# A change to a kernel

A Trainium2 kernel in Tile. Each change is traced through the code before it is run; then its result is given, and at the end why.

## The inputs

From the reference program:

~~~python
D_MODEL = 1024
BATCH = 1
SEQ = 256
DEPTH = 2
MIX_WIDTH = D_MODEL
MLA_HEADS = 8
MLA_V = (MIX_WIDTH // 2) // MLA_HEADS
MLA_NOPE = 64
MLA_ROPE = 32
MLA_Q_LORA = D_MODEL // 4
MLA_KV_LORA = D_MODEL // 8
FOX_HEADS = 8
FOX_HEAD_DIM = (MIX_WIDTH // 2) // FOX_HEADS
FOX_W = FOX_HEADS * FOX_HEAD_DIM
IN_SPLITS = (MLA_Q_LORA, MLA_KV_LORA, MLA_ROPE, FOX_W, FOX_W, FOX_W, FOX_HEADS)
IN_COLS = sum(IN_SPLITS)
Q_BLOCK = 128
ROPE_THETA = 10000.0
D_FF = D_MODEL * 7 // 2
N_EXPERTS = 8
TOP_K = 2
EPS = 1e-6
kernel_name = "hybrid_mla_fox_adaln_moe_trunk"
_drawn_inputs = setup_inputs
def setup_inputs(seed: int = 0) -> dict:
    key = jax.random.key(seed)
    ks = jax.random.split(key, 24)
    L, LD, LM = DEPTH, (DEPTH + 1) // 2, DEPTH // 2
    D, F, E = D_MODEL, D_FF, N_EXPERTS
    def nrm(k, shape, scale):
        return jax.random.normal(k, shape, jnp.float32) * scale
    def gain(k, shape):
        return 1.0 + 0.05 * jax.random.normal(k, shape, jnp.float32)
    positions = (jnp.arange(SEQ, dtype=jnp.int32)[None, :]
                 + jax.random.randint(ks[2], (BATCH, 1), 0, 1024, dtype=jnp.int32))
    return {
        "x": nrm(ks[0], (BATCH, SEQ, D), 1.0),
        "c": nrm(ks[1], (BATCH, D), 1.0),
        "positions": positions,
        "ada_w": nrm(ks[3], (L, D, 6 * D), 0.5 * D ** -0.5),
        "ada_b": nrm(ks[4], (L, 6 * D), 0.02),
        "attn_norm_g": gain(ks[5], (L, D)),
        "w_in": nrm(ks[6], (L, D, IN_COLS), D ** -0.5),
        "q_norm_g": gain(ks[7], (L, MLA_Q_LORA)),
        "w_uq": nrm(ks[8], (L, MLA_Q_LORA, MLA_HEADS * (MLA_NOPE + MLA_ROPE)), MLA_Q_LORA ** -0.5),
        "kv_norm_g": gain(ks[9], (L, MLA_KV_LORA)),
        "w_ukv": nrm(ks[10], (L, MLA_KV_LORA, MLA_HEADS * (MLA_NOPE + MLA_V)), MLA_KV_LORA ** -0.5),
        "fox_forget_b": jax.random.uniform(ks[11], (L, FOX_HEADS), jnp.float32, 1.0, 4.0),
        "mla_out_g": gain(ks[12], (L, MLA_HEADS * MLA_V)),
        "fox_out_g": gain(ks[13], (L, FOX_W)),
        "w_o": nrm(ks[14], (L, MIX_WIDTH, D), MIX_WIDTH ** -0.5),
        "ffn_norm_g": gain(ks[15], (L, D)),
        "dense_w_gate": nrm(ks[16], (LD, D, F), D ** -0.5),
        "dense_w_up": nrm(ks[17], (LD, D, F), D ** -0.5),
        "dense_w_down": nrm(ks[18], (LD, F, D), F ** -0.5),
        "router_w": nrm(ks[19], (LM, D, E), D ** -0.5),
        "moe_w_gate": nrm(ks[20], (LM, E, D, F), D ** -0.5),
        "moe_w_up": nrm(ks[21], (LM, E, D, F), D ** -0.5),
        "moe_w_down": nrm(ks[22], (LM, E, F, D), F ** -0.5),
        "final_norm_g": gain(ks[23], (D,)),
    }
def setup_inputs(seed=0):
    import zlib
    import numpy as np
    out = dict(_drawn_inputs(seed))
    spreads = {}
    factors = {'q_norm_g': 5.492, 'mla_out_g': 2.803, 'fox_out_g': 3.305}
    for name, (base, spread) in spreads.items():
        noise = np.random.default_rng([zlib.crc32(name.encode()), seed]).standard_normal(out[name].shape)
        drawn = base * np.exp(spread * noise) if base else spread * noise
        out[name] = __import__('jax').numpy.asarray(drawn.astype(out[name].dtype))
    for name, factor in factors.items():
        out[name] = (out[name] * factor).astype(out[name].dtype)
    return out
~~~

## The kernel

This version passes the check below. Parts that the changes do not touch are left out, as marked.

~~~python
import math
from contextlib import ExitStack
import numpy as np
import concourse.bass as bass
import concourse.tile as tile
from concourse import mybir
from concourse.bass import ds
from concourse._compat import with_exitstack
F32 = mybir.dt.float32
F32R = mybir.dt.float32r
BF16 = mybir.dt.bfloat16
I32 = mybir.dt.int32
U32 = mybir.dt.uint32
AF = mybir.ActivationFunctionType
ALU = mybir.AluOpType
AX = mybir.AxisListType
P = 128
D = 1024
KD = D // P
S = 256
NB = S // P
H = 8
HD = 64
ROPE = 32
FF = 3584
NF = FF // P
E = 8
CH = 4
FC = FF // CH
NFC = FC // P
DEPTH = 2
EPS = 1e-6
MLA_SCALE = 96.0 ** -0.5
FOX_SCALE = 0.125
NEG = -1.0e30
CAP = P
V_ADAB, V_ATTN, V_FFN, V_QN, V_KVN, V_OUT, V_FB = 0, 48, 56, 64, 66, 67, 75
V_LAYER = 76
C_ID, C_TRI, C_ONES, C_MASK, C_IOTA, C_FREQ, C_PHASE, C_SIGN = 0, 128, 256, 384, 640, 768, 769, 770
C_ALL = 772
RAW = 2048
RAW_BUFS = 8
SPLIT = 1024
SPLIT_BUFS = 4
MORE_BUFS = 2
LAST = 3
TWO_PI = 2.0 * math.pi
ROUND = 12582912.0
PI_IN = 3.1415925
def _two_pi_parts():
    a = np.float32(6.28125)
    b = np.float32(np.floor((TWO_PI - float(a)) * 2.0 ** 21) / 2.0 ** 21)
    c = np.float32(TWO_PI - float(a) - float(b))
    return float(a), float(b), float(c)
class Stream:
    def __init__(self, nc, sources, pieces, raw_pool, split_pool, fold):
        self.nc, self.sources, self.pieces = nc, sources, pieces
        self.raw_pool, self.split_pool, self.fold = raw_pool, split_pool, fold
        self.left = [0] * len(sources)
        for u, *_ in pieces:
            self.left[u] += 1
        self.raw, self.pool_of, self.bufs = {}, {}, RAW_BUFS
        self.loaded = self.oldest = self.next_prep = 0
        self.prepped = self.given = self.released = 0
        self.ready, self.late = [], []
    def extend(self, pool):
        for i in range(MORE_BUFS):
            self.pool_of[self.loaded + i] = pool
        self.bufs += MORE_BUFS
        self.load()
    def load(self, most=None):
        while self.oldest < len(self.sources) and not self.left[self.oldest]:
            self.raw.pop(self.oldest)
            self.oldest += 1
        while self.loaded < min(self.oldest + (most or self.bufs), len(self.sources)):
            src, n = self.sources[self.loaded]
            pool = self.pool_of.setdefault(self.loaded, self.pool_of.get(self.loaded - self.bufs,
                                                                          self.raw_pool))
            t = pool.tile([P, RAW], F32, tag="raw", name=f"raw{self.loaded}")
            self.nc.sync.dma_start(t[:, :n], src)
            self.raw[self.loaded] = t
            self.loaded += 1
    def prep(self):
        u, o, n, what = self.pieces[self.next_prep]
        self.load()
        raw = self.raw[u][:, o:o + n]
        i = self.next_prep
        self.next_prep += 1
        self.left[u] -= 1
        if what is not None:
            done = self.fold(raw, *what)
            if done is not None:
                self.late.append([done, 6])
        else:
            hi = self.split_pool.tile([P, SPLIT], F32R, tag="whi", name=f"whi{i}")
            lo = self.split_pool.tile([P, SPLIT], F32R, tag="wlo", name=f"wlo{i}")
            self.nc.scalar.activation(hi[:, :n], raw, AF.Copy)
            self.nc.vector.tensor_sub(lo[:, :n], raw, hi[:, :n].bitcast(F32))
            self.ready.append((hi[:, :n], lo[:, :n]))
            self.prepped += 1
        self.load()
    def pump(self, most=None, need=0):
        n = 0
        while self.next_prep < len(self.pieces) and (most is None or n < most):
            if self.pieces[self.next_prep][3] is None:
                ahead = SPLIT_BUFS if self.prepped < self.given + need else SPLIT_BUFS - 1
                if self.prepped >= self.released + ahead:
                    break
            self.prep()
            n += 1
    def idle(self, most):
        self.released = self.given
        self.pump(most)
        self.settle()
    def settle(self, every=False):
        left = []
        for item in self.late:
            if every or item[1] <= 0:
                item[0]()
            else:
                item[1] -= 1
                left.append(item)
        self.late = left
    def get(self, n=1):
        self.settle()
        self.released = self.given
        self.pump(need=n)
        self.given += n
        got, self.ready = self.ready[:n], self.ready[n:]
        assert len(got) == n
        return got if n > 1 else got[0]
@with_exitstack
def trunk_kernel(ctx: ExitStack, tc: tile.TileContext, x, c, positions, w_early, w_moe, router_w,
                 vecs, ada_b, final_g, consts, out):
    nc = tc.nc
    keep = ctx.enter_context(tc.tile_pool(name="keep", bufs=1))
    raw_pool = ctx.enter_context(tc.tile_pool(name="raws", bufs=RAW_BUFS))
    split_pool = ctx.enter_context(tc.tile_pool(name="splits", bufs=SPLIT_BUFS))
    tiny = ctx.enter_context(tc.tile_pool(name="tiny", bufs=2))
    psum = ctx.enter_context(tc.tile_pool(name="psum", bufs=1, space=bass.MemoryType.PSUM))
    ctx.enter_context(tc.manual_schedule())
    def scratch(shape, dtype, name):
        return tiny.tile(shape, dtype, tag="w2", name=name, bufs=4)
    def bank(tag, shape, name):
        return psum.tile(shape, F32, tag=tag, name=name, bufs={"A": 4, "B": 2, "C": 2}[tag])
    c_sb = keep.tile([P, KD], F32, name="c_sb")
    cn = keep.tile([P, C_ALL], F32, name="cn")
    vc = keep.tile([P, DEPTH * V_LAYER], F32, name="vc")
    x_sb = keep.tile([P, NB, D], F32, name="x_sb")
    rw = keep.tile([P, KD * E + P - E], F32, name="rw")
    pos_i = keep.tile([P, S], I32, name="pos_i")
    mod = [keep.tile([P, 48], F32, name=f"mod{l}") for l in range(DEPTH)]
    rope_t = keep.tile([P, S], F32, name="rope_t")
    eps = keep.tile([P, 1], F32, name="eps")
    one = keep.tile([P, 1], F32, name="one")
    nc.sync.dma_start(c_sb, c)
    nc.sync.dma_start(pos_i[64:P], bass.AP(tensor=positions.tensor, offset=positions.offset,
                                           ap=[[0, 64], [1, S]]))
    nc.sync.dma_start(cn, consts)
    nc.gpsimd.memset(rw[:, KD * E:], 0.0)
    nc.vector.memset(eps, EPS)
    nc.vector.memset(one, 1.0)
    ident = cn[:, C_ID:C_ID + P]
    tri = cn[:, C_TRI:C_TRI + P]
    ones = cn[:, C_ONES:C_ONES + P]
    mask = cn[:, C_MASK:C_MASK + 2 * P]
    iota = cn[:, C_IOTA:C_IOTA + P]
    def vec(l, at, n):
        return vc[:, l * V_LAYER + at:l * V_LAYER + at + n]
    rows = {}
    def row(src, name, pool, at=0, n=D):
        t = pool.tile([P, n], F32, name=name)
        nc.gpsimd.dma_start(t, bass.AP(tensor=src.tensor, offset=src.offset + at, ap=[[0, P], [1, n]]))
        return t
    c_act = keep.tile([P, KD], F32, name="c_act")
    nc.scalar.activation(c_act, c_sb, AF.Silu)
    fold_bank = ["B"]
    accs = {}
    def fold(w, l, section, k):
        if k == 0:
            accs[l, section] = tiny.tile([P, D], F32, name="acc")
            nc.vector.tensor_scalar(accs[l, section], w, c_act[:, 0:1], None, ALU.mult)
            return None
        acc = accs[l, section]
        nc.vector.scalar_tensor_tensor(acc, w, c_act[:, k:k + 1], acc, ALU.mult, ALU.add)
        if k < KD - 1:
            return None
        def done():
            if section in (2, 5):
                for hf in range(2):
                    ps = bank(fold_bank[0], [P, 512], "ps_fold")
                    g = rows[l, section][:, hf * 512:hf * 512 + 512]
                    nc.tensor.matmul(ps, ones, acc[:, hf * 512:hf * 512 + 512], start=True, stop=True)
                    nc.vector.tensor_add(g, g, ps)
            else:
                ps = bank(fold_bank[0], [P, P + KD], "ps_fold")
                for j in range(KD):
                    nc.tensor.matmul(ps[:, j:j + P], acc[:, j * P:(j + 1) * P], ones,
                                     start=True, stop=True)
                nc.vector.tensor_add(mod[l][:, section * KD:section * KD + KD], ps[:, 0:KD],
                                     vec(l, V_ADAB + section * KD, KD))
        return done
    sources, pieces = [], []
    def unit(src, parts):
        n = sum(size_of(y) for y in parts)
        sources.append((bass.AP(tensor=src[0].tensor, offset=src[0].offset + src[1], ap=[[n, P], [1, n]]), n))
        o = 0
        for y in parts:
            place[y] = (len(sources) - 1, o)
            o += size_of(y)
        return P * n
    place = {}
    order = early_order()
    at = 0
    for parts in early_units():
        at += unit((w_early, at), parts)
    at = {}
    o = 0
    for e in range(E):
        for ch in range(CH):
            for parts in moe_units(e, ch):
                at[parts[0]] = (w_moe, o, parts)
                o += P * sum(size_of(y) for y in parts)
    for y in moe_order():
        if y in at:
            unit(at[y][:2], at[y][2])
        order.append(y)
    for y in order:
        pieces.append((*place[y], size_of(y), y[1:] if y[0] == "ada" else None))
    ws = Stream(nc, sources, pieces, raw_pool, split_pool, fold)
    def mm3(out_, lh, ll, rh, rl, start, stop):
        nc.tensor.matmul(out_, lh, rh, start=start, stop=False)
        nc.tensor.matmul(out_, lh, rl, start=False, stop=False)
        nc.tensor.matmul(out_, ll, rh, start=False, stop=stop)
    def square_sum(src, dst):
        j = scratch([P, 512], BF16, "junk")
        nc.scalar.activation(j, src, AF.Square, accum_out=dst)
    def row_r(ss, n, name):
        r = tiny.tile([P, 1], F32, name="r_" + name, bufs=4)
        part = eps
        for i in range(ss.shape[1] - 1):
            m = tiny.tile([P, 1], F32, name="rs_m", bufs=4)
            nc.vector.scalar_tensor_tensor(m, ss[:, i:i + 1], 1.0 / n, part, ALU.mult, ALU.add)
            part = m
        nc.scalar.activation(r, ss[:, -1:], AF.Ln, scale=1.0 / n, bias=part)
        nc.scalar.activation(r, r, AF.Exp, scale=-0.5)
        return r
    def row_diag(ss, n, name):
        r = row_r(ss, n, name)
        dg = tiny.tile([P, P], F32, name="diag", bufs=4)
        nc.vector.tensor_scalar(dg, ident, r, None, ALU.mult)
        return r, dg
    def turned(src, b, dg, ps):
        for kk in range(len(ps)):
            for j in range(2):
                k = 2 * kk + j
                nc.tensor.matmul(ps[kk][:, j, b * P:(b + 1) * P], src[:, b, k * P:(k + 1) * P], dg,
                                 start=True, stop=True)
    def turned_x():
        ps = [bank(tag, [P, 2, S], "ps_nt") for tag in "BBCC"]
        for b in range(NB):
            ss = tiny.tile([P, 2], F32, name="ss", bufs=4)
            for hf in range(2):
                square_sum(x_sb[:, b, hf * 512:hf * 512 + 512], ss[:, hf:hf + 1])
            turned(x_sb, b, row_diag(ss, D, "x")[1], ps)
        return ps
    def scale_of(l, at_g, section, pool, name):
        a = pool.tile([P, KD], F32, name=name)
        nc.vector.scalar_tensor_tensor(a, mod[l][:, section * 8:section * 8 + 8], 1.0,
                                       vec(l, at_g, KD), ALU.add, ALU.mult)
        return a
    def split(hi, lo, src):
        nc.scalar.activation(hi, src, AF.Copy)
        nc.vector.tensor_sub(lo, src, hi.bitcast(F32))
    def modulated_T(l, at_g, sc, sh, ps, put):
        a = scale_of(l, at_g, sc, tiny, "a_col")
        n = len(ps)
        def made(kk):
            hf = scratch([P, 2, S], F32, "hf")
            for j in range(2):
                k = 2 * kk + j
                shift = mod[l][:, sh * KD + k:sh * KD + k + 1]
                if kk % 2:
                    nc.scalar.activation(hf[:, j], ps[kk][:, j], AF.Identity, scale=a[:, k:k + 1], bias=shift)
                else:
                    nc.vector.tensor_scalar(hf[:, j], ps[kk][:, j], a[:, k:k + 1], shift, ALU.mult, ALU.add)
            return hf
        hf = [made(0), made(1)]
        for kk in range(n):
            if kk + 2 < n:
                hf.append(made(kk + 2))
            put(kk, hf[kk])
        return a
    def split_T(hi, lo):
        return lambda kk, hf: split(hi[:, 2 * kk:2 * kk + 2], lo[:, 2 * kk:2 * kk + 2], hf)
    def close(l, section, acc, parts, n):
        ps = [bank(tag, [P, 2, S], "ps_nt") for tag in "BBCC"]
        ss = [tiny.tile([P, 2], F32, name="ss", bufs=4) for _ in range(NB)]
        rs = []
        for b in range(NB):
            for hf in range(2):
                for i in range(n):
                    if (b, hf, i) == (1, 1, n - 1):
                        turned(x_sb, 0, rs[0][1], ps)
                    parts(i, b, hf)
                c = slice(hf * 512, hf * 512 + 512)
                t = scratch([P, 512], F32, "gated")
                nc.vector.tensor_mul(t, acc[b][hf], rows[l, section][:, c])
                nc.vector.tensor_add(x_sb[:, b, c], x_sb[:, b, c], t)
                square_sum(x_sb[:, b, c], ss[b][:, hf:hf + 1])
            rs.append(row_diag(ss[b], D, "x"))
        turned(x_sb, 1, rs[1][1], ps)
        return ps, [r for r, _ in rs]
    def rope_table():
        ang = scratch([P, S], F32, "ang")
        kf = scratch([P, S], F32, "kf")
        h = slice(64, P)
        nc.vector.tensor_copy(ang[h], pos_i[h])
        nc.vector.tensor_scalar(ang[h], ang[h], cn[h, C_FREQ:C_FREQ + 1], None, ALU.mult)
        nc.vector.tensor_scalar(kf[h], ang[h], 1.0 / TWO_PI, ROUND, ALU.mult, ALU.add)
        nc.vector.tensor_scalar(kf[h], kf[h], -ROUND, None, ALU.add)
        for part in _two_pi_parts():
            nc.vector.scalar_tensor_tensor(ang[h], kf[h], -part, ang[h], ALU.mult, ALU.add)
        nc.vector.tensor_scalar(ang[h], ang[h], cn[h, C_PHASE:C_PHASE + 1], None, ALU.add)
        nc.vector.tensor_scalar(kf[h], ang[h], math.pi, -TWO_PI, ALU.is_gt, ALU.mult)
        nc.vector.tensor_add(ang[h], ang[h], kf[h])
        nc.vector.tensor_scalar(ang[h], ang[h], -PI_IN, PI_IN, ALU.max, ALU.min)
        nc.scalar.activation(rope_t[h], ang[h], AF.Sin, scale=cn[h, C_SIGN:C_SIGN + 1])
    def mixer(l, pool, ps_x):
        hT_hi = pool.tile([P, KD, S], F32R, tag="hi8", name="hT_hi")
        hT_lo = pool.tile([P, KD, S], F32R, tag="lo8", name="hT_lo")
        modulated_T(l, V_ATTN, 1, 0, ps_x, split_T(hT_hi, hT_lo))
        def project(ps, w):
            hi, lo = w
            hi = hi.rearrange("p (k m) -> p k m", k=KD)
            lo = lo.rearrange("p (k m) -> p k m", k=KD)
            for k in range(KD):
                mm3(ps, hi[:, k], lo[:, k], hT_hi[:, k], hT_lo[:, k], k == 0, k == KD - 1)
            after()
        aside = []
        def after():
            ws.idle(2)
            for steps in aside:
                next(steps, None)
        ps_q = bank("A", [P, 2, S], "ps_q")
        ps_k = bank("A", [P, 2, S], "ps_k")
        sq = pool.tile([P, 3, S], F32, tag="sq", name="sq", bufs=1)
        fq = pool.tile([P, H, S], F32, tag="q", name="fq")
        fk = pool.tile([P, H, S], F32, tag="k", name="fk")
# ... lines 350 to 352 left out
        rot = pool.tile([P, S], F32, name="rot")
        cq_hi = pool.tile([P, 3, S], F32R, name="cq_hi")
        cq_lo = pool.tile([P, 3, S], F32R, name="cq_lo")
        def forget():
            def head_rows(name):
                return pool.tile([P, 3 * P], F32, tag="pr", name=name, bufs=3)[0:8, 0:S]
# ... lines 359 to 376 left out
        def norm_low_rank():
# ... lines 378 to 383 left out
            r = pool.tile([P, 2, S], F32, name="r_lr")
# ... lines 385 to 388 left out
            cf = pool.tile([P, 3, S], F32, tag="sq", name="cf", bufs=1)
            for m in range(3):
                nc.vector.scalar_tensor_tensor(cf[:, m], ps_q[:, m] if m < 2 else ps_k[:, 0],
                                               vec(l, V_QN + m, 1), r[:, m // 2], ALU.mult, ALU.mult)
            yield
            split(cq_hi, cq_lo, cf)
        for m in range(2):
            project(ps_q[:, m], ws.get())
        nc.scalar.activation(sq[:, 0:2], ps_q, AF.Square)
        for m in range(2):
            project(ps_k[:, m], ws.get())
        nc.scalar.activation(sq[:, 2], ps_k[:, 0], AF.Square)
        aside += [forget(), norm_low_rank()]
        for dst in (fq, fk):
            for g in range(2):
                ps = bank("A", [P, 2, S], "ps_f")
                for m in range(2):
                    project(ps[:, m], ws.get())
                nc.vector.tensor_copy(dst[0:64, 4 * g:4 * g + 4:2], ps[0:64])
                nc.scalar.activation(dst[0:64, 4 * g + 1:4 * g + 4:2], ps[64:P], AF.Copy)
        v = [pool.tile([P, NB, 512], F32, name=f"v{g}") for g in range(2)]
        ps_v = [bank("A", [P, 512], "ps_v") for _ in range(NB)]
        for kk in range(4):
            hi, lo = ws.get()
            for j in range(2):
                kd = 2 * kk + j
# ... lines 415 to 422 left out
        def latent():
            nonlocal q, k
            q = pool.tile([P, H, S], F32, tag="q", name="q")
            k = pool.tile([P, H, S], F32, tag="k", name="k")
            nc.vector.tensor_copy(k[64:96], rot[64:96, None, :].to_broadcast([32, H, S]))
            for g in range(2):
                hi, lo = ws.get()
                hi = hi.rearrange("p (h k m) -> p h k m", h=4, k=2)
                lo = lo.rearrange("p (h k m) -> p h k m", h=4, k=2)
                for i in range(2):
# ... lines 433 to 442 left out
                    nc.vector.tensor_add(q[64:96, h0:h0 + 2], rq[64:96], rq[96:P])
            hi, lo = ws.get()
            hi = hi.rearrange("p (h m) -> p h m", h=H)
            lo = lo.rearrange("p (h m) -> p h m", h=H)
            for i in range(4):
# ... lines 448 to 450 left out
                if i % 2:
                    nc.vector.tensor_copy(k[0:64, 2 * i:2 * i + 2], ps[0:64])
                else:
                    nc.scalar.activation(k[0:64, 2 * i:2 * i + 2], ps[0:64], AF.Copy)
            for b in range(NB):
# ... lines 456 to 460 left out
        sums = pool.tile([P, 2, NB, H], F32, name="sums")
        heads = [(1, h) for h in range(H)] + [(0, h) for h in range(H)]
        prob, probT, o_ps = {}, {}, {}
        onT_hi = pool.tile([P, KD, S], F32R, tag="hi8", name="onT_hi")
        onT_lo = pool.tile([P, KD, S], F32R, tag="lo8", name="onT_lo")
        def score(g, h):
            qt, kt, n, sc = (fq, fk, 96, FOX_SCALE) if g else (q, k, 96, MLA_SCALE)
            ps = bank("A", [P, 3 * P], "ps_s")
            nc.tensor.matmul(ps[:, 0:P], qt[:n, h, 0:P], kt[:n, h, 0:P], start=True, stop=True)
            nc.tensor.matmul(ps[:, P:], qt[:n, h, P:S], kt[:n, h], start=True, stop=True)
            sm = pool.tile([P, 3 * P], F32, name="sm", bufs=2)
            mx = tiny.tile([P, NB], F32, name="mx", bufs=3)
            pr = pool.tile([P, 3 * P], F32, tag="pr", name="pr", bufs=3)
# ... lines 474 to 480 left out
        def turn(g, h):
            pr = prob.pop((g, h))
            ps = bank("B", [P, 3 * P], "ps_t")
            for i in range(3):
                nc.tensor.transpose(ps[:, i * P:(i + 1) * P], pr[:, i * P:(i + 1) * P], ident)
            pt = pool.tile([P, 3 * P], F32, name="pt", bufs=2)
            nc.scalar.activation(pt, ps, AF.Copy)
            probT[g, h] = pt
        def weigh(g, h):
            if h == 0:
                o_ps[g] = [bank("C", [P, 512], "ps_o") for _ in range(NB)]
            pt = probT.pop((g, h))
            d = slice(h * HD, min(h + 2, H) * HD)
            nc.tensor.matmul(o_ps[g][0][:, d], pt[:, 0:P], v[g][:, 0, d], start=True, stop=True)
            nc.tensor.matmul(o_ps[g][1][:, d], pt[:, P:2 * P], v[g][:, 0, d], start=True, stop=False)
            nc.tensor.matmul(o_ps[g][1][:, d], pt[:, 2 * P:], v[g][:, 1, d], start=False, stop=True)
        o_sb, o_dg = {}, {}
        def group_sums(g):
            rec = pool.tile([P, NB, H], F32, name="rec", bufs=2)
            nc.vector.reciprocal(rec, sums[:, g])
            o_sb[g] = pool.tile([P, NB, 512], F32, name="o_sb")
# ... lines 502 to 506 left out
            for b in range(NB):
                ss = tiny.tile([P, 1], F32, name="ss_o", bufs=4)
                square_sum(o_sb[g][:, b], ss)
                o_dg[g].append(row_diag(ss, 512, "o")[1])
        def group_T(g):
            ps = [bank("B", [P, 2, S], "ps_nt") for _ in range(2)]
            for b in range(NB):
                turned(o_sb[g], b, o_dg[g][b], ps)
            for kk in range(2):
                for j in range(2):
                    i = 4 * g + 2 * kk + j
                    gain = vec(l, V_OUT + i, 1)
                    nc.scalar.activation(onT_hi[:, i], ps[kk][:, j], AF.Copy, scale=gain)
                    nc.vector.scalar_tensor_tensor(onT_lo[:, i], ps[kk][:, j], gain,
                                                   onT_hi[:, i].bitcast(F32), ALU.mult, ALU.subtract)
        acc = []
        def out_part(kd, w, b, hf, start, stop):
            hi, lo = w
            t = slice(b * P, (b + 1) * P)
            c = slice(hf * 512, hf * 512 + 512)
            mm3(acc[b][hf], onT_hi[:, kd, t], onT_lo[:, kd, t], hi[:, c], lo[:, c], start, stop)
        def out_first(kd):
            if not acc:
                acc.extend([bank("A", [P, 512], "ps_w") for _ in range(2)] for _ in range(NB))
            w = ws.get()
            for b in range(NB):
                for hf in range(2):
                    out_part(kd, w, b, hf, kd == 4, False)
        n = len(heads)
        for i in range(n + 3):
            if i == H:
                latent()
            if i < n:
                score(*heads[i])
            else:
                out_first(4 + i - n)
            if 2 <= i < n + 2:
# ... lines 544 to 550 left out
            if 1 <= i < n:
                ws.idle(1)
        group_sums(0)
        out_first(7)
        group_T(0)
        out_first(0)
        last = ws.get(3)
        ws.settle(True)
        ws.pump(1, need=1)
        return close(l, 2, acc, lambda i, b, hf: out_part(1 + i, last[i], b, hf, False, i == 2), 3)
    def dense(l, pool, ps_x):
        hT_hi = pool.tile([P, KD, S], F32R, name="dT_hi")
        hT_lo = pool.tile([P, KD, S], F32R, name="dT_lo")
        modulated_T(l, V_FFN, 4, 3, ps_x, split_T(hT_hi, hT_lo))
        acc = [[bank("A", [P, 512], "ps_d") for _ in range(2)] for _ in range(NB)]
        fold_bank[0] = "C"
        gs = {}
        def down(j, w, b, hf):
            t = slice(b * P, (b + 1) * P)
            c = slice(hf * 512, hf * 512 + 512)
            mm3(acc[b][hf], gs[j][0][:, t], gs[j][1][:, t], w[0][:, c], w[1][:, c], j == 0, j == NF - 1)
        nc.scalar.preload_act_table_set("silu_and_others")
        for j in range(NF):
            ps = bank("B", [P, 2, S], "ps_gu")
            for i in range(2):
                hi, lo = ws.get()
                hi = hi.rearrange("p (k m) -> p k m", k=KD)
                lo = lo.rearrange("p (k m) -> p k m", k=KD)
                for k in range(KD):
                    mm3(ps[:, i], hi[:, k], lo[:, k], hT_hi[:, k], hT_lo[:, k], k == 0, k == KD - 1)
                ws.idle(2)
            if 0 < j < NF - LAST + 1:
                w = ws.get()
                for b in range(NB):
                    for hf in range(2):
                        down(j - 1, w, b, hf)
                ws.idle(2)
            s = pool.tile([P, S], F32, name="silu", bufs=2)
            nc.scalar.activation(s, ps[:, 0], AF.Silu)
            nc.vector.tensor_mul(s, s, ps[:, 1])
            g_hi = pool.tile([P, S], F32R, name="dg_hi", bufs=LAST + 1)
            g_lo = pool.tile([P, S], F32R, name="dg_lo", bufs=LAST + 1)
            split(g_hi, g_lo, s)
            gs[j] = (g_hi, g_lo)
        last = ws.get(LAST)
        ws.settle(True)
        ws.pump(1, need=1)
        nc.scalar.preload_act_table_set("natural_log_exp_and_others")
        fold_bank[0] = "B"
        return close(l, 5, acc, lambda i, b, hf: down(NF - LAST + i, last[i], b, hf), LAST)
    def experts(l, outer, ps_x, rs):
        a = scale_of(l, V_FFN, 4, outer, "a_moe")
        xn = [outer.tile([P, NB, D], BF16, name=f"xn{i}") for i in range(3)]
        ident16 = outer.tile([P, P], BF16, name="ident16")
        tri16 = outer.tile([P, P], BF16, name="tri16")
        ones16 = outer.tile([P, P], BF16, name="ones16")
        for dst, src in ((ident16, ident), (tri16, tri), (ones16, ones)):
            nc.gpsimd.tensor_copy(dst, src)
        posm = outer.tile([P, NB, E], F32, name="posm")
        gates = outer.tile([P, NB, E], F32, name="gates")
        most = outer.tile([P, 1], I32, name="most")
        def shift_col(k):
            return mod[l][:, 24 + k:25 + k]
        with tc.tile_pool(name="route", bufs=1) as pool:
            hT = pool.tile([P, KD, S], F32, name="rT")
            rest = [pool.tile([P, D], F32, name="rest", bufs=2) for _ in range(NB)]
            nc.scalar.activation(xn[0][:, 0], x_sb[:, 0], AF.Copy, scale=rs[0])
            for k in range(KD):
                if k % 4 < 2:
                    nc.vector.tensor_scalar(hT[:, k], ps_x[k // 2][:, k % 2], a[:, k:k + 1],
                                            shift_col(k), ALU.mult, ALU.add)
                else:
                    nc.scalar.activation(hT[:, k], ps_x[k // 2][:, k % 2], AF.Identity,
                                         scale=a[:, k:k + 1], bias=shift_col(k))
# ... lines 625 to 636 left out
            lg = pool.tile([P, NB, E], F32, name="lg")
            top = pool.tile([P, NB, E], F32, name="top")
            ix = pool.tile([P, NB, E], U32, name="ix")
            ixf = pool.tile([P, NB, 2], F32, name="ixf")
            w = pool.tile([P, 4, NB], F32, name="w")
            oh = pool.tile([P, 2, NB, E], F32, name="oh")
            sel = pool.tile([P, NB, E], BF16, name="sel")
# ... lines 644 to 669 left out
        with tc.tile_pool(name="moe", bufs=1) as pool:
            back, xe = {}, {}
            def gather(e):
                pk = pool.tile([P, NB, CAP], BF16, name="pick")
                for b in range(NB):
                    nc.vector.tensor_scalar(pk[:, b], iota, posm[:, b, e:e + 1], None, ALU.is_equal)
                hi = pool.tile([P, KD, CAP], F32R, name="xe_hi", bufs=2)
                lo = pool.tile([P, KD, CAP], F32R, name="xe_lo", bufs=2)
# ... lines 678 to 681 left out
                bt = pool.tile([P, S], F32R, name="back", bufs=2)
# ... lines 683 to 702 left out
            def wide(e, ps):
                xe_hi, xe_lo = xe[e]
                for k in range(KD):
                    hi, lo = ws.get()
                    n = FC // 2
                    for lh, w in ((xe_hi, hi), (xe_hi, lo), (xe_lo, hi)):
                        for hf in range(2):
                            nc.tensor.matmul(ps[hf][:, :n], lh[:, k], w[:, hf * n:(hf + 1) * n],
                                             start=(k == 0 and lh is xe_hi and w is hi),
                                             stop=(k == KD - 1 and lh is xe_lo))
                    yield k
            y_ps, y_sb = {}, {}
            def turn(pend):
                act = pend[2]
                g_hi = pool.tile([P, NFC, CAP], F32R, name="g_hi")
                g_lo = pool.tile([P, NFC, CAP], F32R, name="g_lo")
                for f0, f1 in ((0, 4), (4, NFC)):
                    ps = bank("B", [P, 4, P], "ps_gt")
                    for f in range(f0, f1):
                        nc.tensor.transpose(ps[:, f - f0], act[:, f * P:(f + 1) * P], ident)
                    split(g_hi[:, f0:f1], g_lo[:, f0:f1], ps[:, :f1 - f0])
                return (*pend, g_hi, g_lo)
            def down(pend):
# ... lines 726 to 728 left out
                for f in range(NFC):
                    hi, lo = ws.get()
                    for lh, w in ((g_hi, hi), (g_hi, lo), (g_lo, hi)):
                        for hf in range(2):
# ... lines 733 to 735 left out
                if ch == CH - 1:
                    y = [pool.tile([P, 2, 512], F32R, name=n) for n in ("y_hi", "y_lo")]
                    ts = [scratch([P, 512], F32, "yt") for _ in range(2)]
                    for hf in range(2):
                        nc.vector.tensor_mul(ts[hf], y_ps[e][hf], rows[l, 5][:, hf * 512:hf * 512 + 512])
                        nc.scalar.activation(y[0][:, hf], ts[hf], AF.Copy)
                    for hf in range(2):
                        nc.vector.tensor_sub(y[1][:, hf], ts[hf], y[0][:, hf].bitcast(F32))
                    y_sb[e] = y
            def scatter(e, tags="BBBB"):
                y_hi, y_lo = y_sb.pop(e)
                bt = back.pop(e)
                for b in range(NB):
                    for hf in range(2):
# ... lines 750 to 759 left out
            for i, _ in enumerate(gather(0)):
                if i == 1:
                    ws.idle(4)
            for e in range(E):
                ahead = iter(())
                for ch in range(CH):
                    if ch == 2 and e + 1 < E:
                        ahead = gather(e + 1)
                    pg = [bank("A", [P, 512], "ps_gate") for _ in range(2)]
                    for k in wide(e, pg):
# ... lines 770 to 772 left out
                    act = pool.tile([P, FC], F32, name="act", bufs=2)
# ... lines 774 to 778 left out
                    for k in wide(e, pu):
                        if k == 3 and ch == 0 and e - 1 in y_sb:
                            scatter(e - 1)
                        if k % 2:
                            next(ahead, None)
                    for hf in range(2):
                        h = act[:, hf * n:(hf + 1) * n]
                        nc.vector.tensor_mul(h, h, pu[hf][:, :n])
                    pend = (e, ch, act)
                for _ in ahead:
                    pass
            nc.scalar.preload_act_table_set("natural_log_exp_and_others")
            down(turn(pend))
            scatter(E - 1, "AAAA")
        return a, posm, gates, most, xn
    def overflow(l, routed):
        a, posm, gates, most, xn = routed
        n = nc.values_load(most[0:1, 0:1], min_val=0, max_val=S)
        with tc.If(n > CAP):
            with tc.tile_pool(name="over", bufs=1) as pool:
                more = pool.tile([P, NB, E], F32, name="more")
                nc.vector.scalar_tensor_tensor(more, posm, float(CAP), gates, ALU.is_ge, ALU.mult)
                hT = pool.tile([P, KD, S], F32, name="oT")
                for k in range(KD):
                    c = slice(k * P, (k + 1) * P)
                    xf = scratch([P, NB, P], F32, "xf")
                    nc.vector.tensor_add(xf, xn[1][:, :, c], xn[2][:, :, c])
                    nc.vector.tensor_add(xf, xf, xn[0][:, :, c])
                    ps = bank("A", [P, S], "ps_ot")
                    for b in range(NB):
                        nc.tensor.transpose(ps[:, b * P:(b + 1) * P], xf[:, b], ident)
                    nc.vector.tensor_scalar(hT[:, k], ps, a[:, k:k + 1], mod[l][:, 24 + k:25 + k],
                                            ALU.mult, ALU.add)
                wall = w_moe.rearrange("(e n) -> e n", e=E)
                with tc.For_i(0, E, 1) as e:
                    acc = [[bank("A", [P, 512], "ps_oa") for _ in range(2)] for _ in range(NB)]
                    for ch in range(CH):
                        wt, o = {}, ch * MOE_CHUNK
                        for parts in moe_units(0, ch):
                            n_ = sum(size_of(y) for y in parts)
                            if parts[0][0] == "d":
                                t = pool.tile([P, n_], F32, name=f"od{parts[0][3]}")
                            else:
                                t = raw_pool.tile([P, RAW], F32, tag="raw", name="ow")
                            nc.sync.dma_start(t[:, :n_], wall[ds(e, 1), o:o + P * n_].rearrange(
                                "a (p n) -> p (a n)", p=P))
                            o += P * n_
                            i = 0
                            for y in parts:
                                wt[y[0], y[3]] = t[:, i:i + size_of(y)]
                                i += size_of(y)
                        for f in range(NFC):
                            ps = bank("B", [P, 2, S], "ps_og")
                            for i in range(2):
                                for k in range(KD):
                                    nc.tensor.matmul(ps[:, i], wt["gu"[i], k][:, f * P:(f + 1) * P],
                                                     hT[:, k], start=(k == 0), stop=(k == KD - 1))
                            s = scratch([P, S], F32, "osilu")
                            nc.scalar.activation(s, ps[:, 0], AF.Silu)
                            nc.vector.tensor_mul(s, s, ps[:, 1])
                            for b in range(NB):
                                for hf in range(2):
                                    nc.tensor.matmul(acc[b][hf], s[:, b * P:(b + 1) * P],
                                                     wt["d", f][:, hf * 512:(hf + 1) * 512],
                                                     start=(ch == 0 and f == 0),
                                                     stop=(ch == CH - 1 and f == NFC - 1))
                    for b in range(NB):
                        for hf in range(2):
                            t = scratch([P, 512], F32, "ogated")
                            nc.vector.tensor_mul(t, acc[b][hf], rows[l, 5][:, hf * 512:hf * 512 + 512])
                            xs = x_sb[:, b, hf * 512:hf * 512 + 512]
                            nc.vector.scalar_tensor_tensor(xs, t, more[:, b, ds(e, 1)], xs, ALU.mult,
                                                           ALU.add)
    for l in range(DEPTH):
        for section in (2, 5):
            rows[l, section] = None
    row_pool = ctx.enter_context(tc.tile_pool(name="rowp", bufs=1))
    def gate_row(l, section):
        rows[l, section] = row_pool.tile([P, D], F32, tag=f"gate{section}", name=f"gate{section}_{l}")
        nc.sync.dma_start(rows[l, section],
                            bass.AP(tensor=ada_b.tensor,
                                    offset=ada_b.offset + l * 6 * D + section * D,
                                    ap=[[0, P], [1, D]]))
    rope_table()
    nc.scalar.preload_act_table_set("natural_log_exp_and_others")
    ws.load(3)
    nc.sync.dma_start(x_sb, x.rearrange("(b p) d -> p b d", p=P))
    nc.sync.dma_start(vc, vecs)
    ws.pump(8)
    ps_x = turned_x()
    ws.pump(8)
    fold_bank[0] = "A"
    ws.settle(True)
    fold_bank[0] = "B"
    nc.sync.dma_start(rw[:, :KD * E], router_w.rearrange("p k e -> p (k e)"))
    gate_row(0, 2)
    gate_row(0, 5)
    with tc.tile_pool(name="mix0", bufs=1) as pool:
        ps_x, _ = mixer(0, pool, ps_x)
    gate_row(1, 2)
    with tc.tile_pool(name="ffn0", bufs=1) as pool:
        ps_x, _ = dense(0, pool, ps_x)
    gate_row(1, 5)
    with tc.tile_pool(name="mix1", bufs=1) as pool:
        ps_x, rs = mixer(1, pool, ps_x)
    more_pool = ctx.enter_context(tc.tile_pool(name="raws2", bufs=MORE_BUFS))
    ws.extend(more_pool)
    with tc.tile_pool(name="ffn1", bufs=1) as outer:
        routed = experts(1, outer, ps_x, rs)
        overflow(1, routed)
    with tc.tile_pool(name="fin", bufs=1) as pool:
        fg = pool.tile([P, D], F32, name="fg")
        nc.sync.dma_start(fg, bass.AP(tensor=final_g.tensor, offset=final_g.offset, ap=[[0, P], [1, D]]))
        o = out.rearrange("(b p) d -> p b d", p=P)
        halves = [slice(i * 512, i * 512 + 512) for i in range(2)]
        rs = []
        for b in range(NB):
            ss = tiny.tile([P, 2], F32, name="ss", bufs=4)
            for i in range(2):
                square_sum(x_sb[:, b, halves[i]], ss[:, i:i + 1])
            rs.append(row_r(ss, D, "x"))
        for b in range(NB):
            for c in halves:
                t = pool.tile([P, 512], F32, name="fin", bufs=4)
                nc.vector.scalar_tensor_tensor(t, x_sb[:, b, c], rs[b], fg[:, c], ALU.mult, ALU.mult)
                nc.sync.dma_start(o[:, b, c], t)
def size_of(piece):
    return FC if piece[0] in ("g", "u") else 1024
def woven(pieces, folds):
    out, n = [], 0
    for i, x in enumerate(pieces):
        out.append(x)
        upto = (i + 1) * len(folds) // len(pieces)
        out += folds[n:upto]
        n = upto
    return out
def ada(l, *sections):
    return [("ada", l, s, k) for s in sections for k in range(KD)]
def early_order():
    order = ada(0, 0, 1)
    for l in range(DEPTH):
        into = [("in", l, u, m) for u in range(4) for m in range(4)]
        low = [("uq", l, 0), ("uq", l, 1), ("ukv", l)]
        wo = [("wo", l, k) for k in (4, 5, 6, 7, 0, 1, 2, 3)]
        if l == 0:
            order += woven(into, ada(0, 4, 3)) + low + ada(0, 2) + wo
            ffn = []
            for j in range(NF):
                ffn += [("dg", j), ("du", j)]
                if 0 < j < NF - LAST + 1:
                    ffn.append(("dd", j - 1))
            order += woven(ffn, ada(0, 5) + ada(1, 0, 1, 2, 3, 4))
            order += [("dd", NF - LAST + i) for i in range(LAST)]
        else:
            order += woven(into, ada(1, 5)) + low + wo
    return order
def early_units():
    units, half = [], {}
    for x in early_order():
        kind = x[0] == "ada"
        if kind in half:
            half.pop(kind).append(x)
        else:
            units.append([x])
            half[kind] = units[-1]
    return units
def moe_units(e, ch):
    g, u = ([(w, e, ch, k) for k in range(KD)] for w in "gu")
    d = [("d", e, ch, f) for f in range(NFC)]
    return [w[i:i + 2] for w in (g, u, d) for i in range(0, len(w), 2)]
def moe_order():
    order, prev = [], []
    for e in range(E):
        for ch in range(CH):
            order += [("g", e, ch, k) for k in range(KD)] + prev + [("u", e, ch, k) for k in range(KD)]
            prev = [("d", e, ch, f) for f in range(NFC)]
    return order + prev
MOE_CHUNK = P * (2 * KD * FC + NFC * D)
def lay_out(inputs):
    f = {k: np.asarray(v) for k, v in inputs.items()}
    def stationary(w):
        k, n = w.shape
        return w.reshape(k // P, P, n // P, P).transpose(2, 1, 0, 3)
    def moving(w):
        k, n = w.shape
        return w.reshape(k // P, P, n)
    part = {}
    for l in range(DEPTH):
        a = f["ada_w"][l].reshape(P, KD, 6, D)
        for _, _, s, k in ada(l, *range(6)):
# ... lines 969 to 997 left out
    def joined(units):
        return np.concatenate([np.concatenate([part[x].reshape(P, -1) for x in u], 1).reshape(-1)
                               for u in units])
    w_early = joined(early_units())
    w_moe = joined([u for e in range(E) for ch in range(CH) for u in moe_units(e, ch)])
    def col(a):
        return a.reshape(-1, P).T
    vecs = []
    for l in range(DEPTH):
        fb = np.zeros((P, 1), np.float32)
        fb[:H, 0] = f["fox_forget_b"][l]
        vecs += [col(f["ada_b"][l]), col(f["attn_norm_g"][l]), col(f["ffn_norm_g"][l]),
                 col(f["q_norm_g"][l]), col(f["kv_norm_g"][l]), col(f["mla_out_g"][l]),
                 col(f["fox_out_g"][l]), fb]
# ... lines 1012 to 1021 left out
    cn[64:, C_FREQ] = np.tile(freq, 4)
# ... lines 1023 to 1025 left out
    return {
        "x": f["x"].reshape(S, D), "c": f["c"].reshape(P, KD),
        "positions": f["positions"].reshape(S), "w_early": w_early, "w_moe": w_moe,
        "router_w": moving(f["router_w"][0]).transpose(1, 0, 2), "vecs": vecs, "ada_b": f["ada_b"].reshape(-1),
        "final_g": f["final_norm_g"], "consts": cn,
    }
def kernel(**inputs):
# ... lines 1033 to 1037 left out
    for name, a in lay_out(inputs).items():
        a = np.ascontiguousarray(a)
        arrays[f"in_{name}_dram"] = a
        args.append(nc.dram_tensor(f"in_{name}_dram", a.shape, mybir.dt.from_np(a.dtype),
                                   kind="ExternalInput").ap())
    args.append(nc.dram_tensor("out_0_dram", (S, D), F32, kind="ExternalOutput").ap())
    with _tile.TileContext(nc) as tc:
# ... lines 1045 to 1048 left out
~~~

## The check

Each version is built for the chip and then run in the instruction-level simulator with its race detector on. The run must end, and the outputs must be finite and agree with the reference within bounds. A version can fail by a data race, a semaphore race, a deadlock, NaN or inf, wrong values, a read of memory that it has not written, or a refusal by the build. The simulator fills memory that was never written with NaN and refuses most reads of bytes that still belong to an earlier tile. Tile gives a tile its slot at its first write; tiles of one tag take their slots in the order in which the code first writes them, while other ready work may be reordered; a deadlock over slots is found when the kernel is built.

## Change 1, to the kernel above

~~~diff
--- before.py
+++ after.py
@@ -39,9 +39,9 @@
 C_ID, C_TRI, C_ONES, C_MASK, C_IOTA, C_FREQ, C_PHASE, C_SIGN = 0, 128, 256, 384, 640, 768, 769, 770
 C_ALL = 772
 RAW = 2048
-RAW_BUFS = 8
+RAW_BUFS = 6
 SPLIT = 1024
-SPLIT_BUFS = 4
+SPLIT_BUFS = 6
 MORE_BUFS = 2
 LAST = 3
 TWO_PI = 2.0 * math.pi
~~~

### Trace

1. The diff is one hunk with two constants.
- `RAW_BUFS` 8 to 6: sets `bufs` of pool "raws" (tag "raw", `[P, RAW]` F32) and `self.bufs` in `Stream`; `overflow` also takes tag "raw" from `raw_pool`.
- `SPLIT_BUFS` 4 to 6: sets `bufs` of pool "splits" (tags "whi", "wlo", `[P, SPLIT]` F32R) and `ahead` in `pump`.
- No PSUM bank, shape, operand or engine changes.

2. SBUF. A raw slot is 2048 × 4 = 8192 bytes a partition. A split slot pair is 2 × 1024 × 4 = 8192. Before: 8 × 8192 + 4 × 8192 = 98304. After: 6 × 8192 + 6 × 8192 = 98304. The total is the same.

3. Can the raw stream hold more than 6 tiles? `load` runs `while self.loaded < min(self.oldest + (most or self.bufs), ...)`, and `oldest` passes unit u only when `left[u]` is 0, after `prep` has issued its last reader. So raw6 is written after raw0's readers are in the code, raw7 after raw1's, and so on to the end. After `extend`, units L and L+1 go to `more_pool` and `bufs` is 8. Unit L+2 takes the pool of L−6 (`raw_pool`), and L+8 takes that of L (`more_pool`). Any window of 8 holds 6 plus 2 tiles, which matches both pools.

4. Does `prep` find `self.raw[u]` loaded? It needs u < oldest + 6. In `early_units` a unit pairs two pieces of one kind. For `into` woven with 16 folds the order alternates one to one, so the span is 1. In `ffn`, 56 + 25 = 81 pieces carry 48 folds; a half fold unit stays open over at most two plain pieces. The widest case is `low`: `("ukv", 0)` pairs with `("wo", 0, 4)` across `ada(0, 2)`, four units, so u = oldest + 4 < oldest + 6. In `moe_order` every unit's pieces are adjacent. The window suffices.

5. Split slots. `pump` stops at `self.prepped >= self.released + ahead`, with `ahead` 6 or 5, so at most 6 pairs are unreleased, against 6 slots. `get(3)` needs prepped ≥ given + 3, which is met. After `last = ws.get(3)`, `ws.pump(1, need=1)` may bring prepped to released + 6: three held, three ahead, six slots. Deeper prefetch issues folds earlier, and `gate_row` timing matters for their `done`: `ada(1, 5)` lies after the first `into` pieces of layer 1 and completes only after eight of them, beyond a lookahead of 6 at the end of `dense`; `gate_row(1, 5)` precedes `mixer(1, ...)`. `ada(1, 2)` lies in `ffn`, after `gate_row(1, 2)`. Those rows are written first.

6. `overflow` also allocates `raw_pool.tile([P, RAW], F32, tag="raw", name="ow")`. Per chunk `moe_units` gives 4 g units (KD = 8, paired), 4 u units and 4 d units (7 pieces). The d units go to `pool` as `od0`, `od2`, `od4`, `od6`. The g and u units make 8 "raw" tiles: ow0 to ow3 for g with k = 0..7, ow4 to ow7 for u, each 2 × 896 columns. The count of 8 equals the old `RAW_BUFS`.

7. Must all 8 be live together? The readers are `nc.tensor.matmul(ps[:, i], wt["gu"[i], k][:, f * P:(f + 1) * P], hT[:, k], ...)` under `for f in range(NFC)`, NFC = 896 / 128 = 7.
- f = 0, i = 0 reads ow0 to ow3; i = 1, k = 0..3 reads ow4 and ow5; k = 4, 5 reads ow6; k = 6, 7 reads ow7.
- f = 3 and f = 6 read all eight again.
With 6 slots, ow0 to ow5 fill the pool. The DMA into ow6 needs a release, and the earliest is ow0 after its read at f = 6, i = 0, k = 1.

8. Could reordering break the cycle by running the g matmuls of all f first? Each f takes `ps = bank("B", [P, 2, S], "ps_og")`, tag B with 2 slots, first written in code order. f = 0 and f = 1 hold both. The tile for f = 0 is released only after `nc.vector.tensor_mul(s, s, ps[:, 1])`, which needs the i = 1 group with k = 4..7, hence ow6 and ow7. So f = 2 gets no bank, f = 6 never reads ow0, and ow6 never gets a slot. The cycle holds on every schedule. `more_pool` gives no relief, since the line names `raw_pool`.

9. The block stands under `tc.If(n > CAP)`. Its instructions are traced at build time whatever `most` holds at run time, and a deadlock over slots is found when the kernel is built. The left-out lines of `experts` that compute `most` therefore do not decide the matter.

10. Weighing: space is unchanged, and the stream's windows match their pools. The overflow branch needs 8 "raw" tiles at once and has 6, a certain slot cycle met at build, before any run-time effect of deeper prefetch. The forecast is a deadlock found by the build.

Verdict before the run: it deadlocks (chance of passing: 4 in 100).

### Result

The version deadlocked.

~~~text
DeadlockException: Deadlock detected!
Tile ow_15240 (needed by I-15241, InstDMACopy from kernel.py::823) is waiting for a slot of tag 'raw' of pool 'raws' (bufs=6); all of that tag's slots are held by ow_15228, ow_15230, ow_15232, ow_15234, ow_15236, ow_15238.
If the tiles on a line above must be live at the same time, raise bufs= for their tag or give some of them another tag.
  line 1044, in kernel: with _tile.TileContext(nc) as tc:
~~~

## Trying a fix

Steps 6 to 8 found it: ow_15228 to ow_15238 are ow0 to ow5 in the 6 slots of `raws`, and ow_15240 is ow6, waiting. With the loop over f as it stands, a repair must supply two more live slots; `more_pool`, idle after the stream, has exactly `MORE_BUFS` = 2, so both constants can stay.

~~~diff
--- before.py
+++ after.py
@@ -820,5 +820,7 @@
                                 t = pool.tile([P, n_], F32, name=f"od{parts[0][3]}")
                             else:
-                                t = raw_pool.tile([P, RAW], F32, tag="raw", name="ow")
+                                spare = parts[0][0] == "u" and parts[0][3] >= KD - 2 * MORE_BUFS
+                                t = (more_pool if spare else raw_pool).tile([P, RAW], F32, tag="raw",
+                                                                            name="ow")
                             nc.sync.dma_start(t[:, :n_], wall[ds(e, 1), o:o + P * n_].rearrange(
                                 "a (p n) -> p (a n)", p=P))
~~~

The u units starting at k = 4 and k = 6 take the two slots of `more_pool`; four g and two u units fill the six of `raw_pool`. All eight fit together, and each chunk reuses both pools after its last reads. `more_pool` is assigned before `overflow` runs and stays open, and no SBUF is added. The remaining risk is a second fault from the deeper split prefetch, which the build stop hid; the fold and slot counts speak against it. Chance of passing: 87 in 100.

The patched version passed the check.

The run confirms that the 6 + 2 slots hold the eight tiles and that the deeper split prefetch passes; the patched version was not run on a chip. Whether it executed the overflow branch is not shown, since `most` is computed in left-out lines. The patch cures the fault and keeps both constants. It gives up the branch's independence from the stream's spare pool: `RAW_BUFS + MORE_BUFS` has to stay at 8 or more.

## Why change 1 failed

The rule comes from the check's slot accounting: tiles of one tag that must be live together need that many slots among the pools they are taken from. Before the change, `RAW_BUFS = 8` happened to equal the 4 + 4 gate and up tiles of a chunk in `overflow`. Nothing else protected those lines: the window in `Stream.load` follows the constant, but the branch allocates its tiles directly.

On a chip. The build stops while the instructions are being ordered, so no program exists and nothing reaches a chip.

The trace in hindsight. The forecast was right, and steps 6 to 8 decided it. Step 5 has two false counts, and neither bears on the fault. `woven(into, ada(1, 5))` spreads 8 folds over 16 pieces, so `ada(1, 5)` completes after the sixteenth `into` piece, not the eighth. After `ws.get(3)`, `ws.pump(1, need=1)` does not reach released + 6: `get` leaves prepped at released + 5, which is not below given + 1 = released + 4, so `ahead` is 5, with three pairs held and two ahead. The first result settles step 9: the block under `tc.If(n > CAP)` is scheduled at build whatever `most` holds. The first build stopped before anything could be simulated. The patched version ran with both constants at 6 and passed, which bears out the conclusions of steps 3 to 5 that the raw windows and the split slots suffice.

To carry over. When a constant that sets a pool's `bufs` is lowered, list every allocation under that pool and tag, including those in a conditional fallback block, and count how many tiles each site keeps live at once.
